# A change to a kernel

A Trainium2 kernel in raw Bass. Each change is traced through the code before it is run; then its result is given, and at the end why.

## The inputs

From the reference program:

~~~python
D_MODEL = 1024
BATCH = 1
SEQ = 512
DEPTH = 2
DEC_BATCH = 1
DEC_SEQ = 64
PAST_LEN = 256
CHUNK = 64
N_A = DEPTH // 2
N_B = DEPTH - N_A
A_HEADS = 16
Q_LORA = 384
KV_LORA = 256
NOPE_DIM = 64
ROPE_DIM = 32
V_DIM = 64
QK_DIM = NOPE_DIM + ROPE_DIM
ROPE_THETA = 10000.0
Q_BLOCK = 128
B_HEADS = 16
B_HEAD_DIM = D_MODEL // B_HEADS
LEFT_CHUNKS = 8
B_WINDOW = LEFT_CHUNKS * CHUNK
REL_CLIP = 128
P_HEADS = 8
N_KEYS = 128
N_EXPERTS = N_KEYS * N_KEYS
P_DKEY = 128
P_HALF = P_DKEY // 2
P_TOPK = 16
PEER_BLOCK = 128
NEG = -1e30
kernel_name = "yoco_mla_band_peer_stream_step"
_drawn_inputs = setup_inputs
def setup_inputs(seed: int = 0) -> dict:
    key = jax.random.key(seed)
    ks = iter(jax.random.split(key, 48))
    def nrm(shape, scale):
        return jax.random.normal(next(ks), shape, jnp.float32) * scale
    def gain(shape):
        return 1.0 + nrm(shape, 0.05)
    D = D_MODEL
    b_cache = min(B_WINDOW, PAST_LEN)
    return {
        "x_prompt": nrm((BATCH, SEQ, D), 1.0),
        "x_sample": nrm((DEC_BATCH, DEC_SEQ, D), 1.0),
        "c_prompt": nrm((BATCH, D), 1.0),
        "c_sample": nrm((DEC_BATCH, D), 1.0),
        "cache_a_ckv": nrm((N_A, DEC_BATCH, PAST_LEN, KV_LORA), 1.0),
        "cache_a_krope": nrm((N_A, DEC_BATCH, PAST_LEN, ROPE_DIM), 1.0),
        "cache_b_k": nrm((DEC_BATCH, b_cache, B_HEADS, B_HEAD_DIM), 1.0),
        "cache_b_v": nrm((DEC_BATCH, b_cache, B_HEADS, B_HEAD_DIM), 1.0),
        "ada_w": nrm((DEPTH, D, 6 * D), 0.5 * D ** -0.5),
        "ada_b": nrm((DEPTH, 6 * D), 0.02),
        "norm_mix_w": gain((DEPTH, D)),
        "norm_ffn_w": gain((DEPTH, D)),
        "a_w_in": nrm((N_A, D, Q_LORA + KV_LORA + ROPE_DIM), D ** -0.5),
        "a_q_lora_norm": gain((N_A, Q_LORA)),
        "a_kv_lora_norm": gain((N_A, KV_LORA)),
        "a_w_uq": nrm((N_A, Q_LORA, A_HEADS * QK_DIM), Q_LORA ** -0.5),
        "a_w_ukv": nrm((N_A, KV_LORA, A_HEADS * (NOPE_DIM + V_DIM)), KV_LORA ** -0.5),
        "a_q_norm": gain((N_A, QK_DIM)),
        "a_k_norm": gain((N_A, QK_DIM)),
        "a_w_o": nrm((N_A, A_HEADS * V_DIM, D), (A_HEADS * V_DIM) ** -0.5),
        "kv_ada_w": nrm((D, 2 * D), 0.5 * D ** -0.5),
        "kv_ada_b": nrm((2 * D,), 0.02),
        "kv_norm_w": gain((D,)),
        "b_w_kv": nrm((D, 2 * B_HEADS * B_HEAD_DIM), D ** -0.5),
        "b_k_norm": gain((B_HEAD_DIM,)),
        "b_w_q": nrm((N_B, D, B_HEADS * B_HEAD_DIM), D ** -0.5),
        "b_q_norm": gain((N_B, B_HEAD_DIM)),
        "b_rel_bias": nrm((N_B, B_HEADS, 2 * REL_CLIP + 1), 0.5),
        "b_w_o": nrm((N_B, B_HEADS * B_HEAD_DIM, D), (B_HEADS * B_HEAD_DIM) ** -0.5),
        "p_w_q": nrm((DEPTH, D, P_HEADS * P_DKEY), D ** -0.5),
        "p_subkeys": nrm((DEPTH, P_HEADS, 2, N_KEYS, P_HALF), P_HALF ** -0.5),
        "p_u": nrm((DEPTH, N_EXPERTS, D), D ** -0.5),
        "p_v": nrm((DEPTH, N_EXPERTS, D), P_HEADS ** -0.5),
    }
def setup_inputs(seed=0):
    import zlib
    import numpy as np
    out = dict(_drawn_inputs(seed))
    spreads = {}
    factors = {'cache_a_krope': 3.75,
     'norm_ffn_w': 2.802,
     'a_q_lora_norm': 8.0,
     'a_q_norm': 8.0,
     'a_k_norm': 8.0,
     'b_q_norm': 8.0,
     'b_rel_bias': 2.943}
    for name, (base, spread) in spreads.items():
        noise = np.random.default_rng([zlib.crc32(name.encode()), seed]).standard_normal(out[name].shape)
        drawn = base * np.exp(spread * noise) if base else spread * noise
        out[name] = __import__('jax').numpy.asarray(drawn.astype(out[name].dtype))
    for name, factor in factors.items():
        out[name] = (out[name] * factor).astype(out[name].dtype)
    return out
~~~

## The kernel

This version passes the check below. Parts that the changes do not touch are left out, as marked.

~~~python
from contextlib import ExitStack
import numpy as np
import concourse.bass as bass
from concourse import mybir
F32 = mybir.dt.float32
U32 = mybir.dt.uint32
ALU = mybir.AluOpType
ACT = mybir.ActivationFunctionType
AX = mybir.AxisListType
D = 1024
C = D // 128
SEQ = 512
DEC = 64
PAST = 256
CHUNK = 64
HEADS = 16
# ... lines 17 to 21 left out
QK = NOPE + ROPE
VD = 64
LAT = Q_LORA + KV_LORA + ROPE
BD = 64
REL = 128
PH = 8
# ... lines 28 to 33 left out
TILES = 5
PT = SEQ // 128
ROWS = [128] * PT + [DEC]
MODS = 14
# ... lines 38 to 46 stand in the diff
STRIDE = 32
# ... lines 48 to 50 left out
FIRST = 4
STRIP = 512
ORDER = [PT] + list(range(PT))
GATES = [0, 1, 1, 1, 1, 2, 3, 3, 3, 3]
# ... lines 55 to 60 left out
def build(nc, a, o):
    ctx = ExitStack()
    with ctx:
        def sb(name, n, parts=128, dt=F32):
            return ctx.enter_context(nc.sbuf_tensor(name, [parts, n], dt))
        sem_names = {}
        def sem(name):
            if name not in sem_names:
                sem_names[name] = ctx.enter_context(nc.semaphore(name))
            return sem_names[name]
        X = sb("X", TILES * D)
        G = sb("G", 2 * D)
        A = sb("A", 43936)
# ... lines 74 to 86 left out
        P = ctx.enter_context(nc.psum_tensor("P", [128, 8, 512], F32))
        xt = [X[:, t * D:(t + 1) * D] for t in range(TILES)]
        G_mix, G_ffn = G[:, 0:D], G[:, D:2 * D]
# ... lines 90 to 107 left out
        xn = A[:, 31520:32544]
# ... lines 109 to 131 left out
        gate = [A[:, 43680 + 128 * b:43808 + 128 * b] for b in range(2)]
# ... lines 133 to 139 stand in the diff
        past_kr = A[:, 30784:30784 + 2 * ROPE].rearrange("p (b n) -> p b n", b=2)
        w_in = matrix(0, LAT, C)
        w_uq = matrix(C * LAT, HEADS * QK, 3)
        w_ukv = matrix(9984, 2 * D, 2)
        lat = A[:, 14368:15040]
        latT = [A[:, at:at + 640].rearrange("p (c n) -> p c n", c=5) for at in (15040, 15680)]
# ... lines 146 to 156 left out
        modTv = modT[:, :].rearrange("p (s j c) -> p s j c", s=2, j=MODS)
        gainv = gain[:, :].rearrange("p (s n c) -> p s n c", s=2, n=5)
        normv = normw[:, :].rearrange("p (n c) -> p n c", n=5)
        SHIFT = {"mix0": 0, "ffn0": 3, "mix1": 6, "ffn1": 9, "kv": 12}
# ... lines 161 to 167 stand in the diff
                norms.append(("mid", ORDER[stage - MIDDLE]))
# ... lines 169 to 198 stand in the diff
        def emptied(kind, i, x):
            if kind == "xn":
                return ("half_modulated", i + 1) if x == 0 else ("hT_ready", norm_at["mix0", ORDER[i]] + 1)
            name, parts = {"keys": ("k_copied", 2), "values": ("v_copied", 2), "lat": ("lat_copied", 2), "latT": ("latents_copied", 2),
# ... lines 203 to 206 left out
        mod_dram = scratch("mod_scratch", 2, MODS, D)
# ... lines 208 to 217 left out
        def mods_of(lo, hi):
            if lo < 1:
# ... lines 220 to 230 stand in the diff
            if not has_middle(stage):
# ... lines 232 to 241 left out
        def row_slot(u, i):
# ... lines 243 to 245 left out
            b, turn = i % (V_SLOTS + U_SLOTS), i // (V_SLOTS + U_SLOTS)
# ... lines 247 to 265 left out
        def pull(side, n=1):
            for _ in range(n):
                next(side, None)
        block = ctx.enter_context(nc.Block())
        @block.sync
        def _(sp):
            def load(dst, src, name, **kw):
# ... lines 273 to 307 stand in the diff
            load(rope[:, :], a["rope"], "const_loaded")
            load(qkw[:, :], a["qkw"].partition_broadcast(128), "const_loaded")
            load(normv, a["norms"].rearrange("n (p c) -> p n c", c=C), "const_loaded")
            load(iota[:, :], a["iota"], "const_loaded")
# ... lines 312 to 328 stand in the diff
                def keys(g):
                    pair = C * u + g
                    if pair >= 2:
                        sp.wait_ge(sem("scores_ready"), 2 * (pair - 1))
# ... lines 333 to 381 left out
                for g in range(C):
                    if g + 2 < C:
                        keys(g + 2)
                    if g + 1 < C:
                        if layer == 1 and g + 2 < C:
# ... lines 387 to 397 stand in the diff
                    if c == 3:
                        sp.wait_ge(sem("out_chunks"), C)
                    elif c >= 4:
                        sp.wait_ge(sem("pq_chunks"), c - 3)
                    load(mid_ring[c % 4], a["p_w_q"][0].rearrange("(p c) n -> p c n", c=C)[:, c, :], f"mid{c % 4}_loaded")
                sp.wait_ge(sem("pq_multiplied"), 2)
            def projections_stored(blocks):
                sp.wait_ge(sem("vA_stored"), 16 * blocks)
# ... lines 406 to 410 left out
            def middle(i):
# ... lines 412 to 427 left out
                sp.wait_ge(sem("bkT_copied"), i + 1)
                load(kB_dram[0][:, :, rows_of(t)].rearrange("g p n -> p g n") if t < PT else kB_dram[1].rearrange("g p n -> p g n"),
                     kTst[:, :, 0:r], "kB_stored")
                sp.wait_ge(sem("bqT_copied"), i + 1)
                load(qB_dram[t, :, :, 0:r].rearrange("g p n -> p g n"), qTst[:, :, 0:r], "qB_stored")
                for name in ("bk_stored", "bv_stored", "vB_stored", "kB_stored", "qB_stored"):
# ... lines 434 to 441 stand in the diff
            load(o["bv_s"][0:PAST - DEC, :], a["past_v"][DEC:PAST, :], "kept_past_stored")
            for u in range(1, UNITS):
                layer, k = place(u)
                if k == 1:
                    sp.wait_ge(sem("mixed"), u)
# ... lines 447 to 479 left out
        def _(pe):
# ... lines 481 to 486 left out
            def turn_norm(kind, t):
                r, b0 = ROWS[t], NORM_BANK[kind]
                pe.wait_ge(sem("xn_ready"), norm_at[kind, t] + 1)
                for c in range(C):
                    ins = pe.transpose(P[:, b0 + c // 4, (c % 4) * 128:(c % 4) * 128 + r], xn[0:r, c:D:C], ident[0:r, 0:r])
                ins.then_inc(sem("xn_turned"), 1)
# ... lines 493 to 503 stand in the diff
                    for c in (2 * h, 2 * h + 1):
# ... lines 505 to 507 left out
                    ins.then_inc(sem("ada_used"), 1)
                    yield
            def block_rows(n):
                kind, k = KEYS_A[n]
                return ROWS[k] if kind == "new" else 128
            def bank(*use):
                for last in before[use]:
                    name, count = emptied(*last)
# ... lines 516 to 519 left out
            def multiply_keys(n, half):
                r = block_rows(n)
                if n < 2:
                    pe.wait_ge(sem("past_lat_loaded"), 32)
# ... lines 524 to 531 stand in the diff
                ins.then_inc(sem("keys_multiplied"), 1)
            def multiply_values(n, half):
                r, b = block_rows(n), bank("values", n, half)
                for c in range(2):
                    ins = pe.matmul(P[0:r, b, :], latents_of(n, c), w_ukv[:, c, D + 512 * half:D + 512 * half + 512], start=(c == 0), stop=(c == 1))
                ins.then_inc(sem("v_multiplied"), 1)
# ... lines 538 to 544 stand in the diff
                ins.then_inc(sem("xn_turned" if half else "half_turned"), 1)
            def multiply_latents(i, x):
                t = ORDER[i]
                r, (lo, hi) = ROWS[t], ((0, Q_LORA), (Q_LORA, LAT))[x]
                pe.wait_ge(sem("hT_ready"), norm_at["mix0", t] + 1)
                pe.wait_ge(sem("w_in_loaded"), 16)
# ... lines 551 to 554 left out
            def turn_latents(i, x):
                r = ROWS[ORDER[i]]
                pe.wait_ge(sem("latents_normed"), i + 1)
                b = bank("latT", i, x)
                for n, c in enumerate(((0, 1, 2), (3, 4))[x]):
                    ins = pe.transpose(P[:, b, n * 128:n * 128 + r], lat[0:r, c * 128:(c + 1) * 128], ident[0:r, 0:r])
                ins.then_inc(sem("latents_turned"), 1)
            def multiply_queries(i, x):
                r = ROWS[ORDER[i]]
                pe.wait_ge(sem("w_uq_loaded"), 16)
                pe.wait_ge(sem("latents_copied"), 2 * i + 2)
                b = bank("q", i, x)
                for c in range(3):
                    ins = pe.matmul(P[0:r, b, 0:384], latT[i % 2][:, c, 0:r], w_uq[:, c, 384 * x:384 * x + 384], start=(c == 0), stop=(c == 2))
                ins.then_inc(sem("q_multiplied"), 1)
# ... lines 570 to 573 left out
            def turn_queries(i):
                pe.wait_ge(sem("q_normed"), i + 1)
                for x in range(4):
                    turn_heads("qT", x, qn_r, ROWS[ORDER[i]], bank("qT", i, x), "q_turned")
            def turn_keys(n):
# ... lines 579 to 585 stand in the diff
                multiply_keys(n, 1)
                yield
                for half in range(2):
# ... lines 589 to 604 stand in the diff
                        multiply_queries(now, x)
                    if x % 2 == 1:
                        yield
                if new:
# ... lines 609 to 634 stand in the diff
                        pe.wait_ge(sem(name), k + 1)
                for i in range(HEADS + 3):
                    n = u * HEADS + i
                    if i < HEADS:
                        pair = n // 2
                        pe.wait_ge(sem(f"keys{pair % 2}_loaded"), keys_loaded(pair))
# ... lines 641 to 774 left out
            def middle(i):
# ... lines 776 to 799 left out
# ... lines 800 to 813 stand in the diff
                    pull(steps.get(x, iter(())))
            pe.wait_ge(sem("qT_copied"), 4 * TILES)
            pe.wait_ge(sem("keysT_copied"), 4 * len(KEYS_A))
# ... lines 817 to 843 left out
        def _(act):
# ... lines 845 to 864 left out
            def block(n):
                kind, k = KEYS_A[n]
                return (0, k) if kind == "new" and k < PT else (1, k if kind == "past" else 2)
            def block_rows(n):
                kind, k = KEYS_A[n]
                return ROWS[k] if kind == "new" else 128
            def copy_raw_keys(n, half):
                r = block_rows(n)
                act.wait_ge(sem("keys_multiplied"), 2 * n + half + 1)
                if n and not half:
                    act.wait_ge(sem("keys_turned"), 4 * n)
                act.copy(kn_r.rearrange("p (h e) -> p h e", h=HEADS)[0:r, 8 * half:8 * half + 8, 0:NOPE],
                         P[0:r, bank_of("keys", n, half), :].rearrange("p (h e) -> p h e", h=8)).then_inc(sem("k_copied"), 1)
            def square_keys(n):
                r = block_rows(n)
# ... lines 880 to 887 stand in the diff
# ... lines 888 to 890 left out
                for half in range(2):
                    act.wait_ge(sem("v_multiplied"), 2 * n + half + 1)
                    act.copy(Vst[0:r, 512 * half:512 * half + 512], P[0:r, bank_of("values", n, half), :]).then_inc(sem("v_copied"), 1)
                act.wait_ge(sem("v_copied"), 2 * n + 2)
                store(vA_dram[s][:, 0:r, b, :].rearrange("g p n -> p g n"), Vst[0:r, :].rearrange("p (g n) -> p g n", g=C), "vA_stored")
            def modulate_rows(i, half):
# ... lines 897 to 907 left out
            def rms_keys(n):
                r = block_rows(n)
                act.wait_ge(sem("keys_squares_summed"), n + 1)
                act.activation(stat[0:r, 48:64], stat[0:r, 32:48], ACT.Sqrt, scale=1.0 / QK, bias=eps[0:r, :]).then_inc(sem("keys_rms"), 1)
            def copy_keys(n):
                r, (s, b) = block_rows(n), block(n)
                for x in range(4):
                    half = x // 2
# ... lines 916 to 923 stand in the diff
                        act.wait_ge(sem("keysT_copied"), 4 * n + x + 1)
# ... lines 925 to 932 stand in the diff
                    act.wait_ge(sem("latents_multiplied"), 2 * i + x + 1)
                    act.copy(lat[0:r, lo:hi], P[0:r, bank_of("lat", i, x), 0:hi - lo]).then_inc(sem("lat_copied"), 1)
            def rms_latents(i):
                r = ROWS[ORDER[i]]
                act.wait_ge(sem("lat_copied"), 2 * i + 2)
                act.activation(T1[0:r, 0:Q_LORA], lat[0:r, 0:Q_LORA], ACT.Square, accum_out=stat[0:r, 2:3])
                step(act.activation(T1[0:r, Q_LORA:Q_LORA + KV_LORA], lat[0:r, Q_LORA:Q_LORA + KV_LORA], ACT.Square, accum_out=stat[0:r, 3:4]))
                act.activation(stat[0:r, 4:5], stat[0:r, 2:3], ACT.Sqrt, scale=1.0 / Q_LORA, bias=eps[0:r, :])
                act.activation(stat[0:r, 5:6], stat[0:r, 3:4], ACT.Sqrt, scale=1.0 / KV_LORA, bias=eps[0:r, :]).then_inc(sem("latents_rms"), 1)
            def copy_latents(i):
# ... lines 943 to 950 left out
            def copy_raw_queries(i, x):
                r = ROWS[ORDER[i]]
                act.wait_ge(sem("q_multiplied"), 4 * i + x + 1)
                if i and x == 0:
                    act.wait_ge(sem("q_turned"), 4 * i)
                act.copy(qn_r[0:r, 384 * x:384 * x + 384], P[0:r, bank_of("q", i, x), 0:384]).then_inc(sem("q_copied"), 1)
# ... lines 957 to 963 stand in the diff
                act.wait_ge(sem("q_squares_summed"), i + 1)
                act.activation(stat[0:r, 80:96], stat[0:r, 64:80], ACT.Sqrt, scale=1.0 / QK, bias=eps[0:r, :]).then_inc(sem("q_rms"), 1)
            def copy_queries(i):
                t = ORDER[i]
                r = ROWS[t]
                for x in range(4):
# ... lines 970 to 976 stand in the diff
                        act.wait_ge(sem("qT_copied"), 4 * i + x + 1)
                        store(qA_dram[t, 8 * half:8 * half + 8, :, 0:r].rearrange("h p n -> p h n"), staged[half][0:QK, :, 0:r], f"qA{half}_stored")
            def project(n):
                now, ahead = n - 2, n - 1
# ... lines 981 to 1015 left out
# ... lines 1016 to 1024 stand in the diff
# ... lines 1025 to 1138 left out
            def project_rest():
                for n in range(EARLY, len(KEYS_A)):
                    yield from project(n)
            def choose_exps(k):
# ... lines 1143 to 1152 stand in the diff
                    pull(steps.get(x, iter(())))
# ... lines 1154 to 1177 left out
        def _(dve):
# ... lines 1179 to 1182 left out
            def divide(kind, t):
                r, i = ROWS[t], norm_at[kind, t]
                dve.wait_ge(sem("rms_ready"), i + 1)
                step(dve.reciprocal(stat[0:r, 6:7], stat[0:r, 1:2]))
                dve.tensor_scalar(xn[0:r, :], xt[t][0:r, :], stat[0:r, 6:7], None, ALU.mult).then_inc(sem("xn_ready"), 1)
# ... lines 1188 to 1211 left out
# ... lines 1212 to 1218 stand in the diff
                dve.wait_ge(sem(name), 16 * 2 * turns)
                for kind in kinds:
                    for s in range(2):
                        ins = dve.scalar_tensor_tensor(gainv[:, s, NORM[kind], :], modTv[:, s, SCALE[kind], :], 1.0, normv[:, NORM[kind], :], ALU.add, ALU.mult)
                return ins
            def sum_key_squares(n):
                kind, k = KEYS_A[n]
# ... lines 1226 to 1234 left out
            def norm_keys(n):
                kind, k = KEYS_A[n]
                r = ROWS[k] if kind == "new" else 128
                kr = lat[0:r, 640:672] if kind == "new" else past_kr[:, n, :]
# ... lines 1239 to 1246 stand in the diff
                step(dve.tensor_tensor(kn[0:r, :, :], kn[0:r, :, :], bc(qkw[0:r, QK:2 * QK].unsqueeze(1), [r, HEADS, QK]), ALU.mult))
                tile = (k if k < PT else 2) if kind == "new" else k
                rotate(kn, r, tile).then_inc(sem("keys_normed"), 1)
            def norm_latents(i):
                r = ROWS[ORDER[i]]
                dve.wait_ge(sem("latents_rms"), i + 1)
                step(dve.reciprocal(stat[0:r, 4:6], stat[0:r, 4:6]))
                dve.scalar_tensor_tensor(lat[0:r, 0:Q_LORA], lat[0:r, 0:Q_LORA], stat[0:r, 4:5], rows_r[0:r, 0:Q_LORA], ALU.mult, ALU.mult)
                dve.scalar_tensor_tensor(lat[0:r, Q_LORA:640], lat[0:r, Q_LORA:640], stat[0:r, 5:6], rows_r[0:r, Q_LORA:640], ALU.mult, ALU.mult)\
                   .then_inc(sem("latents_normed"), 1)
            def sum_query_squares(i):
                r = ROWS[ORDER[i]]
                dve.wait_ge(sem("q_squared"), i + 1)
                dve.tensor_reduce(stat[0:r, 64:80], T1[0:r, 0:HEADS * QK].rearrange("p (h e) -> p h e", h=HEADS), AX.X, ALU.add).then_inc(sem("q_squares_summed"), 1)
            def norm_queries(i):
                t = ORDER[i]
# ... lines 1263 to 1274 stand in the diff
                now, ahead = n - 2, n - 1
# ... lines 1276 to 1283 left out
                        gains(("mix0",), "mods0_loaded").then_inc(sem("mix_gains_ready"), 1)
# ... lines 1285 to 1292 left out
                yield
# ... lines 1294 to 1309 stand in the diff
                for i in range(HEADS + 1):
# ... lines 1311 to 1319 left out
                    if i < HEADS:
# ... lines 1321 to 1326 left out
                        else:
# ... lines 1328 to 1331 left out
                            dve.wait_ge(sem(f"strip{m % 4}_loaded"), 16 * (m // 4 + 1))
                            dve.tensor_tensor_reduce(probs[n % 2][0:r, 0:nk], P[0:r, n % 2, 0:nk], strips[m % 4][0:r, 0:nk], -1.0, -LOWEST,
                                                     ALU.add, ALU.min, peak).then_inc(sem("max_ready"), 1)
                    yield
# ... lines 1336 to 1342 stand in the diff
# ... lines 1343 to 1508 left out
            def middle(i):
# ... lines 1510 to 1523 left out
                yield from head_norm(r, i, "bq", 2, 64, qn_b, rows_r[:, 0:BD])
# ... lines 1525 to 1546 stand in the diff
                    pull(steps.get(x, iter(())))
# ... lines 1548 to 1587 left out
        def _(pool):
# ... lines 1589 to 1596 left out
            def gather_v(layer, k, i):
# ... lines 1598 to 1600 left out
                row, name, _ = row_slot(u, i)
# ... lines 1602 to 1614 left out
# ... lines 1615 to 1620 stand in the diff
                ckv, kr = (o["ckv_p"][128 * t:128 * t + 128, :], o["kr_p"][128 * t:128 * t + 128, :]) if t < PT else (o["ckv_s"], o["kr_s"])
                pool.dma_start(ckv, lat[0:r, Q_LORA:Q_LORA + KV_LORA]).then_inc(sem("lat_stored"), 16)
                pool.dma_start(kr, lat[0:r, 640:672]).then_inc(sem("lat_stored"), 16)
# ... lines 1624 to 1695 left out
~~~

## The check

Each version is built for the chip and then run in the instruction-level simulator with its race detector on. The run must end, and the outputs must be finite and agree with the reference within bounds. A version can fail by a data race, a semaphore race, a deadlock, NaN or inf, wrong values, a read of memory that it has not written, or a refusal by the build. The simulator fills memory that was never written with NaN and refuses most reads of bytes that still belong to an earlier tile.

## Change 1, to the kernel above

~~~diff
--- before.py
+++ after.py
@@ -38,9 +38,9 @@
 ADA_BLOCK = 512
 ADA_BLOCKS = MODS * D // ADA_BLOCK
 ADA_GROUPS = ADA_BLOCKS // 4
-PIECES = [2, 2, 4]
 EARLY = 3
-RAMP = ["llllllQlll" + "aal" * 7 + "a" * 7, "spsssss", "ccp" * 8 + "e" + "ccp" * 7 + "cp" * 5 + "e" + "cp" * 3,
+RAMP = ["ll" + "AAAlAAlAAA" + "BBBBlBBlBB" + "lClClClClCl", "aalal" * 7 + "ll", "ssssLsLsL",
+        "ccp" * 8 + "e" + "ccp" * 6 + "cp" * 7 + "e" + "cp" * 3,
         "bdp" * 9 + "bbd" * 6 + "t" + "rdddrdddrdddrdddrdddr", "kkddh" * 8 + "f" + "kkddh" * 8 + "kkkfddhkkk" + "hhhh"]
 U_SLOTS = 4
 V_SLOTS = 8
@@ -133,7 +133,6 @@
         Y = P[:, 6:8, :]
         placed_row = P[:, 4:6, :].rearrange("p b n -> p (b n)")
         ada_w = [A[:, at:at + 4096].rearrange("p (q n) -> p q n", q=4) for at in (25920, 39712, 35616)]
-        late_w = [ada_w[2], ada_w[1]]
         csT = cs[:, :].rearrange("p (c s) -> p c s", c=C)
         first_mods, early_mods, late_mods = A[:, 30848:30848 + ADA_BLOCK], G[:, 0:2 * ADA_BLOCK], A[:, 33568:33568 + 2 * ADA_BLOCK]
         pastT = A[:, 30272:30784].rearrange("p (c n) -> p c n", c=2)
@@ -161,7 +160,7 @@
         SCALE = {k: v + 1 for k, v in SHIFT.items()}
         GATE = {"mix0": 2, "ffn0": 5, "mix1": 8, "ffn1": 11}
         NORM = {"mix0": 0, "mix1": 1, "ffn0": 2, "ffn1": 3, "kv": 4}
-        norms = [("mix0", t) for t in ORDER[:2]] + [("ffn0", ORDER[0])] + [("mix0", t) for t in ORDER[2:]]
+        norms = [("mix0", ORDER[0]), ("ffn0", ORDER[0])] + [("mix0", t) for t in ORDER[1:]]
         for stage in range(UNITS - 1):
             norms.append((f"ffn{(stage + 1) // TILES}", ORDER[(stage + 1) % TILES]))
             if MIDDLE <= stage < MIDDLE + TILES:
@@ -169,30 +168,33 @@
         norm_at = {x: i for i, x in enumerate(norms)}
         NORM_BANK = {"ffn0": 0, "mid": 0, "ffn1": 0}
         KEYS_A = [("past", 0), ("past", 1), ("new", PT)] + [("new", t) for t in range(PT)]
-        uses = []
-        for n in range(len(KEYS_A)):
+        def parts(kind, i, n):
+            return [(kind, i, x) for x in range(n)]
+        uses = parts("keys", 0, 2) + parts("values", 0, 2) + parts("keysT", 0, 4) + parts("keys", 1, 2)
+        uses += [("xn", 0, 0), ("values", 1, 0), ("xn", 0, 1), ("values", 1, 1)] + parts("lat", 0, 2)
+        uses += parts("latT", 0, 2) + parts("keysT", 1, 4) + parts("q", 0, 4) + parts("keys", 2, 2) + parts("values", 2, 2)
+        uses += parts("qT", 0, 4) + parts("keysT", 2, 4)
+        sample_uses = len(uses)
+        uses += parts("xn", 1, 2) + parts("lat", 1, 2) + parts("latT", 1, 2)
+        for n in range(EARLY, len(KEYS_A)):
             now, ahead = n - 2, n - 1
-            uses += [("keys", n, 0), ("keys", n, 1)]
-            if 0 <= ahead < TILES:
+            uses += parts("keys", n, 2)
+            if ahead < TILES:
                 uses += [("xn", ahead, 0), ("values", n, 0), ("xn", ahead, 1), ("values", n, 1)]
             else:
-                uses += [("values", n, 0), ("values", n, 1)]
+                uses += parts("values", n, 2)
             if now >= 2:
-                uses += [("qT", now - 1, x) for x in range(4)]
-            if 0 <= ahead < TILES:
-                uses += [("lat", ahead, 0), ("lat", ahead, 1)]
-            if now >= 0:
-                uses += [("q", now, x) for x in range(4)]
-            if 0 <= ahead < TILES:
-                uses += [("latT", ahead, 0), ("latT", ahead, 1)]
-            uses += [("keysT", n, x) for x in range(4)]
-            if now == 0:
-                uses += [("qT", 0, x) for x in range(4)]
-        uses += [("qT", TILES - 1, x) for x in range(4)]
+                uses += parts("qT", now - 1, 4)
+            if ahead < TILES:
+                uses += parts("lat", ahead, 2)
+            uses += parts("q", now, 4)
+            if ahead < TILES:
+                uses += parts("latT", ahead, 2)
+            uses += parts("keysT", n, 4)
+        uses += parts("qT", TILES - 1, 4)
         banks, before = {}, {}
         for i, x in enumerate(uses):
-            cycle = (4, 5, 6, 7) if i < uses.index(("qT", 0, 0)) else (4, 5) if x[:2] == ("qT", 0) else (6, 7)
-            banks[x] = cycle[i % len(cycle)]
+            banks[x] = i % 6 if i < sample_uses else 6 + i % 2
             before[x] = [y for y in uses[:i] if banks[y] == banks[x]][-1:]
         def bank_of(*use):
             return banks[use]
@@ -220,11 +222,17 @@
                 return first_mods
             return early_mods[:, ADA_BLOCK * (lo - 1):ADA_BLOCK * (hi - 1)] if lo < EARLY else late_mods[:, ADA_BLOCK * ((lo - EARLY) % 2):ADA_BLOCK * ((hi - EARLY - 1) % 2 + 1)]
         def mods_bank(g):
-            return 3 if g < EARLY else 6 + g % 2
+            return 6 + g % 2
         def piece_slot(p):
-            if p < 4 * EARLY:
-                return ada_w[p % 3], f"ada_w{p % 3}_loaded", 16 * (p // 3 + 1)
-            return late_w[p % 2], f"ada_w{p % 2}_loaded", 16 * (4 * EARLY // 3 + (p - 4 * EARLY) // 2 + 1)
+            slots = [q % 3 if q < 9 else 1 + (q + 1) % 2 for q in range(p + 1)]
+            return ada_w[slots[p]], f"ada_w{slots[p]}_loaded", 16 * slots.count(slots[p])
+        def ada_b(lo, hi, q):
+            return a["ada_b"].rearrange("(g q n) -> q g n", q=4, n=ADA_BLOCK)[q][lo:hi]
+        def mod_rows(lo, hi, q):
+            return mod_dram.rearrange("s j n -> s (j n)").rearrange("s (g q n) -> s q g n", q=4, n=ADA_BLOCK)[:, q, lo:hi, :]
+        def piece_rows(p):
+            g, c = p // 4, 2 * ADA_BLOCK * (p % 4)
+            return a["ada_w"][4 * g:4 * g + 4].rearrange("b p n -> p b n")[:, :, c:c + 2 * ADA_BLOCK]
         def has_middle(stage):
             return MIDDLE <= stage < MIDDLE + TILES
         def pulls(stage, m):
@@ -273,35 +281,22 @@
                 sp.dma_start(dst, src, **kw).then_inc(sem(name), 16)
             def rows_of(t):
                 return slice(t * 128, (t + 1) * 128)
-            ada_b = a["ada_b"].rearrange("(g q n) -> q g n", q=4, n=ADA_BLOCK)
-            mod_rows = mod_dram.rearrange("s j n -> s (j n)").rearrange("s (g q n) -> s q g n", q=4, n=ADA_BLOCK)
             def biases_of_mods(lo, hi, name):
                 for q in range(4):
                     load(mods_of(lo, hi)[32 * q:32 * q + 2, :].rearrange("s (g n) -> s g n", n=ADA_BLOCK),
-                         ada_b[q][lo:hi].partition_broadcast(2), name)
-            def pieces(lo, hi):
-                for p in range(lo, hi):
-                    if 3 <= p < 4 * EARLY:
-                        sp.wait_ge(sem("ada_used"), p - 2)
-                    elif p >= 4 * EARLY:
-                        sp.wait_ge(sem("ada_used"), p - 1)
-                    g, c = p // 4, 2 * ADA_BLOCK * (p % 4)
-                    dst, name, _ = piece_slot(p)
-                    load(dst, a["ada_w"][4 * g:4 * g + 4].rearrange("b p n -> p b n")[:, :, c:c + 2 * ADA_BLOCK], name)
-            def pass_mods(lo, hi, name, turn=1):
+                         ada_b(lo, hi, q).partition_broadcast(2), name)
+            def pass_mods(lo, hi, name):
                 sp.wait_ge(sem("mods_summed"), hi)
                 for q in range(4):
-                    load(mod_rows[:, q, lo:hi, :], mods_of(lo, hi)[32 * q:32 * q + 2, :].rearrange("s (g n) -> s g n", n=ADA_BLOCK), f"{name}_stored")
-                sp.wait_ge(sem(f"{name}_stored"), 16 * 4 * turn)
+                    load(mod_rows(lo, hi, q), mods_of(lo, hi)[32 * q:32 * q + 2, :].rearrange("s (g n) -> s g n", n=ADA_BLOCK), f"{name}_stored")
+                sp.wait_ge(sem(f"{name}_stored"), 16 * 4)
                 for s in range(2):
                     load(modTv[:, s, 2 * lo:2 * hi, :], mod_dram[s, 2 * lo:2 * hi, :].rearrange("j (p c) -> p j c", c=C), f"{name}_loaded")
             load(cT[:, 0:2 * C].rearrange("p (s c) -> p s c", s=2), a["c"].rearrange("s (p c) -> p s c", c=C), "c_loaded")
-            pieces(0, 3)
             sp.wait_ge(sem("cleared"), 4)
             biases_of_mods(0, 1, "biases_loaded")
             load(ident[:, :], a["ident"], "const_loaded")
             load(xt[PT][0:DEC, :], a["xs"], "xs_loaded")
-            pieces(3, 4)
             load(pastT, a["past_ckvT"].rearrange("(c p) n -> p c n", c=2), "past_lat_loaded")
             load(past_kr, a["past_kr"].rearrange("(b p) n -> p b n", b=2), "past_lat_loaded")
             load(w_ukv, a["w_ukv"].rearrange("(c p) n -> p c n", c=2), "w_ukv_loaded")
@@ -312,17 +307,12 @@
             load(masks[:, :], a["masks"], "const_loaded")
             load(rows_r[:, :], a["lora"].partition_broadcast(128), "const_loaded")
             load(w_in, a["w_in"].rearrange("(p c) n -> p c n", c=C), "w_in_loaded")
+            load(w_uq, a["w_uq"].rearrange("(c p) n -> p c n", c=3), "w_uq_loaded")
             pass_mods(0, 1, "mods0")
             biases_of_mods(1, EARLY, "biases_loaded")
-            pieces(4, 6)
-            load(w_uq, a["w_uq"].rearrange("(c p) n -> p c n", c=3), "w_uq_loaded")
+            biases_of_mods(EARLY, EARLY + 2, "biases_loaded")
             for t in range(PT):
                 load(xt[t], a["xp"][rows_of(t), :], "x_loaded")
-            pieces(6, 4 * EARLY)
-            pass_mods(1, EARLY, "mods1")
-            load(G_mix, mod_dram[1, GATE["mix0"], :].partition_broadcast(128), "mix_gate_loaded")
-            biases_of_mods(EARLY, EARLY + 2, "biases_loaded")
-            pieces(4 * EARLY, 4 * EARLY + 11)
             def attention(layer, k):
                 t, u = ORDER[k], unit(layer, k)
                 r, nk, s = ROWS[t], keys_of(t), seq_of(t)
@@ -387,11 +377,6 @@
                             biases(g + 2)
                         values(g + 1)
                     out_rows(g)
-                    if u == 0 and g == 0:
-                        pass_mods(EARLY, EARLY + 2, "mods2")
-                        biases_of_mods(EARLY + 2, ADA_GROUPS, "biases_loaded")
-                    if u == 0 and g < 5:
-                        pieces(4 * EARLY + 11 + g, 4 * EARLY + 12 + g)
             def rows_of_selection():
                 sp.wait_ge(sem("values_summed"), HEADS)
                 for c in range(C):
@@ -434,8 +419,9 @@
                     sp.wait_ge(sem(name), 16 * (i + 1))
                 sp.wait_ge(sem("mid_chunks"), n0 + 3 * C)
             projections_stored(3)
+            sp.wait_ge(sem("ada_used"), 7)
             attention(0, 0)
-            pass_mods(EARLY + 2, ADA_GROUPS, "mods2", 2)
+            sp.wait_ge(sem("ada_used"), 4 * ADA_GROUPS)
             load(skT, a["skT"][0], "skT_loaded")
             rows_of_selection()
             load(o["bk_s"][0:PAST - DEC, :], a["past_k"][DEC:PAST, :], "kept_past_stored")
@@ -493,11 +479,7 @@
             def mod_pieces(lo, hi):
                 for p in range(lo, hi):
                     g, h = p // 4, p % 4
-                    if h == 0 and 0 < g < EARLY:
-                        pe.wait_ge(sem("mods_summed"), g)
-                    elif h == 0 and g == EARLY:
-                        pe.wait_ge(sem("keysT_copied"), 4 * EARLY)
-                    elif h == 0 and g >= EARLY + 2:
+                    if h == 0 and g >= 2:
                         pe.wait_ge(sem("mods_summed"), g - 1)
                     slot, name, count = piece_slot(p)
                     pe.wait_ge(sem(name), count)
@@ -524,8 +506,6 @@
                     pe.wait_ge(sem("w_ukv_loaded"), 16)
                 else:
                     pe.wait_ge(sem("latents_copied"), 2 * (n - 1))
-                    if n == EARLY and half == 0:
-                        pe.wait_ge(sem("mods_summed"), ADA_GROUPS)
                 b = bank("keys", n, half)
                 for c in range(2):
                     ins = pe.matmul(P[0:r, b, :], latents_of(n, c), w_ukv[:, c, 512 * half:512 * half + 512], start=(c == 0), stop=(c == 1))
@@ -538,7 +518,11 @@
             def turn_rows(i, half):
                 t = ORDER[i]
                 r = ROWS[t]
+                if i == 0:
+                    pe.wait_ge(sem("const_loaded"), 16 * 7)
                 pe.wait_ge(sem("xn_ready"), norm_at["mix0", t] + 1)
+                if i == 1 and half == 0:
+                    pe.wait_ge(sem("mods_summed"), ADA_GROUPS)
                 b = bank("xn", i, half)
                 for c in range(4):
                     ins = pe.transpose(P[:, b, c * 128:c * 128 + r], xn[0:r, 4 * half + c:D:C], ident[0:r, 0:r])
@@ -579,7 +563,7 @@
                 pe.wait_ge(sem("keys_normed"), n + 1)
                 for x in range(4):
                     turn_heads("keysT", x, kn_r, block_rows(n), bank("keysT", n, x), "keys_turned")
-            def project(n, pieces, each):
+            def project(n):
                 now, ahead = n - 2, n - 1
                 new = 0 <= ahead < TILES
                 multiply_keys(n, 0)
@@ -589,16 +573,13 @@
                     if new:
                         turn_rows(ahead, half)
                     multiply_values(n, half)
-                pull(pieces, each - each // 2)
                 yield
                 if now >= 2:
                     turn_queries(now - 1)
-                pull(pieces, each // 2)
                 yield
                 if new:
                     multiply_latents(ahead, 0)
                     multiply_latents(ahead, 1)
-                pull(pieces, each - each // 2)
                 yield
                 for x in range(4):
                     if now >= 0:
@@ -609,26 +590,45 @@
                     turn_latents(ahead, 0)
                     turn_latents(ahead, 1)
                 yield
+                if n == 0:
+                    pe.wait_ge(sem("const_loaded"), 16 * 7)
                 turn_keys(n)
-                pull(pieces, each // 2)
                 yield
                 if n == len(KEYS_A) - 1:
                     turn_queries(TILES - 1)
                     yield
+            def project_sample():
+                for x in range(4):
+                    multiply_queries(0, x)
+                yield
+                multiply_keys(2, 0)
+                multiply_keys(2, 1)
+                yield
+                multiply_values(2, 0)
+                multiply_values(2, 1)
+                yield
+                turn_queries(0)
+                yield
+                turn_keys(2)
+                yield
+            def latents_of_first_tile():
+                turn_rows(1, 0)
+                turn_rows(1, 1)
+                yield
+                multiply_latents(1, 0)
+                multiply_latents(1, 1)
+                yield
+                turn_latents(1, 0)
+                turn_latents(1, 1)
+                yield
             pe.wait_ge(sem("c_ready"), 1)
-            pieces = mod_pieces(0, 4 * ADA_GROUPS)
-            pull(pieces, 4)
-            pe.wait_ge(sem("const_loaded"), 16 * 7)
-            for n in range(EARLY):
-                for _ in project(n, pieces, PIECES[n] // 2):
-                    pass
             def attention(layer, k):
                 t, u = ORDER[k], unit(layer, k)
                 r, nk, bl = ROWS[t], keys_of(t), blocks_of(t)
                 if u:
                     pe.wait_ge(sem("scores_copied"), u)
                 else:
-                    pe.wait_ge(sem("mods_summed"), EARLY)
+                    pe.wait_ge(sem("keysT_copied"), 4 * EARLY)
                     pe.wait_ge(sem("qT_copied"), 4)
                 if layer == 1:
                     for name in ("bkT_copied", "bqT_copied", "bv_copied"):
@@ -800,14 +800,12 @@
                 yield
             def project_rest():
                 for n in range(EARLY, len(KEYS_A)):
-                    yield from project(n, iter(()), 0)
-            def queries_of_sample():
-                turn_queries(0)
-                yield
+                    yield from project(n)
             def rows_of_experts():
                 turn_experts(0, 0)
                 yield
-            steps = {"l": pieces, "Q": queries_of_sample(), "a": attention(0, 0), "s": select(0, 0), "p": project_rest(), "b": attention(0, 1),
+            steps = {"l": mod_pieces(0, 4 * ADA_GROUPS), "A": project(0), "B": project(1), "C": project_sample(), "L": latents_of_first_tile(),
+                     "a": attention(0, 0), "s": select(0, 0), "p": project_rest(), "b": attention(0, 1),
                      "t": rows_of_experts(), "r": select(0, 1), "h": attention(0, 2)}
             for part in RAMP:
                 for x in part:
@@ -880,8 +878,8 @@
                 act.wait_ge(sem("k_copied"), 2 * n + 2)
                 if n:
                     act.wait_ge(sem("keys_squares_summed"), n)
-                if n >= 3:
-                    act.wait_ge(sem("q_squares_summed"), n - 2)
+                if n >= 2:
+                    act.wait_ge(sem("q_squares_summed"), max(n - 2, 1))
                 act.activation(T1[0:r, 0:D].rearrange("p (h e) -> p h e", h=HEADS), kn_r.rearrange("p (h e) -> p h e", h=HEADS)[0:r, :, 0:NOPE],
                                ACT.Square).then_inc(sem("keys_squared"), 1)
             def copy_values(n):
@@ -916,8 +914,8 @@
                     act.wait_ge(sem("keys_turned"), 4 * n + x + 1)
                     if x % 2 == 0 and n:
                         act.wait_ge(sem(f"kA{half}_stored"), 16 * n)
-                        if n >= 3:
-                            act.wait_ge(sem(f"qA{half}_stored"), 16 * (n - 2))
+                        if n >= 2:
+                            act.wait_ge(sem(f"qA{half}_stored"), 16 * max(n - 2, 1))
                     act.copy(staged[half][0:QK, 4 * (x % 2):4 * (x % 2) + 4, 0:r],
                              P[0:QK, bank_of("keysT", n, x), :].rearrange("p (h n) -> p h n", h=4)[:, :, 0:r]).then_inc(sem("keysT_copied"), 1)
                     if x % 2 == 1:
@@ -925,8 +923,8 @@
                         store(kA_dram[s][8 * half:8 * half + 8, :, 128 * b:128 * b + r].rearrange("h p n -> p h n"), staged[half][0:QK, :, 0:r], f"kA{half}_stored")
             def copy_raw_latents(i):
                 r = ROWS[ORDER[i]]
-                act.wait_ge(sem("keys_normed"), i + 2)
                 if i:
+                    act.wait_ge(sem("keys_normed"), i + 2)
                     act.wait_ge(sem("lat_stored"), 32 * i)
                     act.wait_ge(sem("latents_turned"), 2 * i)
                 for x, (lo, hi) in enumerate(((0, Q_LORA), (Q_LORA, LAT))):
@@ -957,7 +955,7 @@
             def square_queries(i):
                 r = ROWS[ORDER[i]]
                 act.wait_ge(sem("q_copied"), 4 * i + 4)
-                act.wait_ge(sem("keys_normed"), i + 3)
+                act.wait_ge(sem("keys_normed"), i + 3 if i else 2)
                 act.activation(T1[0:r, 0:HEADS * QK], qn_r[0:r, :], ACT.Square).then_inc(sem("q_squared"), 1)
             def rms_queries(i):
                 r = ROWS[ORDER[i]]
@@ -970,7 +968,7 @@
                     half = x // 2
                     act.wait_ge(sem("q_turned"), 4 * i + x + 1)
                     if x % 2 == 0:
-                        act.wait_ge(sem(f"kA{half}_stored"), 16 * (i + 3))
+                        act.wait_ge(sem(f"kA{half}_stored"), 16 * (i + 3 if i else 2))
                     act.copy(staged[half][0:QK, 4 * (x % 2):4 * (x % 2) + 4, 0:r],
                              P[0:QK, bank_of("qT", i, x), :].rearrange("p (h n) -> p h n", h=4)[:, :, 0:r]).then_inc(sem("qT_copied"), 1)
                     if x % 2 == 1:
@@ -1016,9 +1014,33 @@
                 if n == len(KEYS_A) - 1:
                     copy_queries(TILES - 1)
                     yield
-            for n in range(EARLY):
-                for _ in project(n):
-                    pass
+            def project_sample():
+                for x in range(4):
+                    copy_raw_queries(0, x)
+                square_queries(0)
+                yield
+                rms_queries(0)
+                copy_raw_keys(2, 0)
+                copy_raw_keys(2, 1)
+                square_keys(2)
+                yield
+                copy_values(2)
+                rms_keys(2)
+                yield
+                copy_queries(0)
+                yield
+                copy_keys(2)
+                yield
+            def latents_of_first_tile():
+                squares("mix0", ORDER[1])
+                modulate_rows(1, 0)
+                modulate_rows(1, 1)
+                yield
+                copy_raw_latents(1)
+                rms_latents(1)
+                yield
+                copy_latents(1)
+                yield
             def attention(layer, k):
                 t, u = ORDER[k], unit(layer, k)
                 r, nk, bl = ROWS[t], keys_of(t), blocks_of(t)
@@ -1143,10 +1165,7 @@
                 for group in range(2):
                     choose_exp(0, k, group)
                     yield
-            def queries_of_sample():
-                copy_queries(0)
-                yield
-            steps = {"Q": queries_of_sample(), "a": attention(0, 0), "s": select(0, 0), "p": project_rest(), "e": choose_exps(0), "b": attention(0, 1),
+            steps = {"A": project(0), "B": project(1), "C": project_sample(), "L": latents_of_first_tile(), "a": attention(0, 0), "s": select(0, 0), "p": project_rest(), "e": choose_exps(0), "b": attention(0, 1),
                      "r": select(0, 1), "f": choose_exps(1), "h": attention(0, 2)}
             for part in RAMP:
                 for x in part:
@@ -1212,7 +1231,10 @@
             dve.tensor_tensor(csT[:, :, 0:2], cT[:, 0:2 * C].rearrange("p (s c) -> p c s", s=2),
                               cT[:, 2 * C:4 * C].rearrange("p (s c) -> p c s", s=2), ALU.mult).then_inc(sem("c_ready"), 1)
             def sum_mods(g):
-                dve.wait_ge(sem("biases_loaded"), 16 * 4 * (1 if g < 1 else 2 if g < EARLY else 3 if g < EARLY + 2 else 4))
+                if g < EARLY + 2:
+                    dve.wait_ge(sem("biases_loaded"), 16 * 4 * (1 if g < 1 else 3))
+                else:
+                    dve.wait_ge(sem("last_biases_loaded"), 16 * 4)
                 dve.wait_ge(sem("ada_used"), 4 * (g + 1))
                 dve.tensor_tensor(mods_of(g, g + 1), P[:, mods_bank(g), :], mods_of(g, g + 1), ALU.add).then_inc(sem("mods_summed"), 1)
             def gains(kinds, name, turns=1):
@@ -1239,8 +1261,8 @@
                 kn = kn_r.rearrange("p (h e) -> p h e", h=HEADS)
                 dve.wait_ge(sem("keys_rms"), n + 1)
                 step(dve.reciprocal(stat[0:r, 48:64], stat[0:r, 48:64]))
-                if n >= 3:
-                    dve.wait_ge(sem("q_normed"), n - 2)
+                if n >= 2:
+                    dve.wait_ge(sem("q_normed"), max(n - 2, 1))
                 inv = stat[0:r, 48:64].unsqueeze(2)
                 dve.tensor_tensor(kn[0:r, :, 0:NOPE], kn[0:r, :, 0:NOPE], bc(inv, [r, HEADS, NOPE]), ALU.mult)
                 step(dve.tensor_tensor(kn[0:r, :, NOPE:QK], bc(kr.unsqueeze(1), [r, HEADS, ROPE]), bc(inv, [r, HEADS, ROPE]), ALU.mult))
@@ -1263,12 +1285,11 @@
                 r = ROWS[t]
                 dve.wait_ge(sem("q_rms"), i + 1)
                 step(dve.reciprocal(stat[0:r, 80:96], stat[0:r, 80:96]))
-                dve.wait_ge(sem("keys_normed"), i + 3)
+                dve.wait_ge(sem("keys_normed"), i + 3 if i else 2)
                 qn = qn_r.rearrange("p (h e) -> p h e", h=HEADS)
                 step(dve.tensor_tensor(qn[0:r, :, :], qn[0:r, :, :], bc(stat[0:r, 80:96].unsqueeze(2), [r, HEADS, QK]), ALU.mult))
                 step(dve.tensor_tensor(qn[0:r, :, :], qn[0:r, :, :], bc(qkw[0:r, 0:QK].unsqueeze(1), [r, HEADS, QK]), ALU.mult))
                 rotate(qn, r, t if t < PT else 2).then_inc(sem("q_normed"), 1)
-            sum_mods(0)
             dve.wait_ge(sem("const_loaded"), 16 * 7)
             step(dve.tensor_scalar(qkw[:, 0:QK], qkw[:, 0:QK], float(QK) ** -0.5, None, ALU.mult))
             def project(n):
@@ -1294,16 +1315,26 @@
                 if now >= 0:
                     sum_query_squares(now)
                 yield
-                if 1 <= n < EARLY:
-                    sum_mods(n)
                 yield
                 if n == len(KEYS_A) - 1:
                     norm_queries(TILES - 1)
                     yield
-            for n in range(EARLY):
-                for _ in project(n):
-                    pass
-            step(gains(("ffn0",), "mods1_loaded"))
+            def project_sample():
+                sum_query_squares(0)
+                yield
+                norm_queries(0)
+                sum_key_squares(2)
+                yield
+                norm_keys(2)
+                yield
+                yield
+                yield
+            def latents_of_first_tile():
+                divide("mix0", ORDER[1])
+                yield
+                norm_latents(1)
+                yield
+                yield
             def attention(layer, k):
                 t, u = ORDER[k], unit(layer, k)
                 r, nk = ROWS[t], keys_of(t)
@@ -1336,7 +1367,10 @@
                 for _ in range(3):
                     yield
                 dve.wait_ge(sem("out_chunks"), C * (u + 1))
-                dve.wait_ge(sem("mix_gate_loaded"), 16 * (GATES[u] + 1))
+                if GATES[u]:
+                    dve.wait_ge(sem("mix_gate_loaded"), 16 * GATES[u])
+                else:
+                    dve.wait_ge(sem("first_gate_loaded"), 16)
                 step(dve.tensor_tensor(xn[0:r, :].rearrange("p (b n) -> p b n", b=2), P[0:r, 4:6, :],
                                        G_mix[0:r, :].rearrange("p (b n) -> p b n", b=2), ALU.mult))
                 dve.tensor_tensor(xt[t][0:r, :], xt[t][0:r, :], xn[0:r, :], ALU.add).then_inc(sem("mixed"), 1)
@@ -1525,22 +1559,23 @@
             def project_rest():
                 for n in range(EARLY, len(KEYS_A)):
                     yield from project(n)
-            def late_mods_summed():
-                for p in range(4 * EARLY, 4 * ADA_GROUPS):
+            def all_mods_summed():
+                for p in range(4 * ADA_GROUPS):
                     if p % 4 == 3:
                         sum_mods(p // 4)
                     yield
-            def queries_of_sample():
-                norm_queries(0)
-                yield
             def rows_of_experts():
                 list_rows(0, 0)
                 yield
+            def prepare_first():
+                step(gains(("ffn0",), "mods1_loaded"))
+                yield from prepare(0, 0)
             def first_dots():
                 for j in range(COLS[ORDER[0]]):
                     dot(0, 0, j)
                     yield
-            steps = {"l": late_mods_summed(), "Q": queries_of_sample(), "a": attention(0, 0), "s": prepare(0, 0), "p": project_rest(), "c": choose(0, 0),
+            steps = {"l": all_mods_summed(), "A": project(0), "B": project(1), "C": project_sample(), "L": latents_of_first_tile(),
+                     "a": attention(0, 0), "s": prepare_first(), "p": project_rest(), "c": choose(0, 0),
                      "b": attention(0, 1), "t": rows_of_experts(), "r": prepare(0, 1), "d": first_dots(), "k": choose(0, 1), "h": attention(0, 2)}
             for part in RAMP:
                 for x in part:
@@ -1615,6 +1650,37 @@
             pool.memset(first_mods, 0.0).then_inc(sem("cleared"), 1)
             pool.memset(early_mods, 0.0).then_inc(sem("cleared"), 1)
             pool.memset(late_mods, 0.0).then_inc(sem("cleared"), 1)
+            def load(dst, src, name):
+                pool.dma_start(dst, src).then_inc(sem(name), 16)
+            def store_mods(lo, hi, name):
+                pool.wait_ge(sem("mods_summed"), hi)
+                for q in range(4):
+                    load(mod_rows(lo, hi, q), mods_of(lo, hi)[32 * q:32 * q + 2, :].rearrange("s (g n) -> s g n", n=ADA_BLOCK), f"{name}_stored")
+            def load_mods(lo, hi, name, turn=1):
+                pool.wait_ge(sem(f"{name}_stored"), 16 * 4 * turn)
+                for s in range(2):
+                    load(modTv[:, s, 2 * lo:2 * hi, :], mod_dram[s, 2 * lo:2 * hi, :].rearrange("j (p c) -> p j c", c=C), f"{name}_loaded")
+            for p in range(4 * ADA_GROUPS):
+                if p == 4:
+                    pool.wait_ge(sem("w_in_loaded"), 16)
+                if p >= 3:
+                    pool.wait_ge(sem("ada_used"), p - 2 if p < 9 else p - 1)
+                slot, name, _ = piece_slot(p)
+                load(slot, piece_rows(p), name)
+                if p == 13:
+                    store_mods(1, EARLY, "mods1")
+                elif p == 14:
+                    load_mods(1, EARLY, "mods1")
+                    load(G_mix, mod_dram[1, GATE["mix0"], :].partition_broadcast(128), "first_gate_loaded")
+                elif p == 21:
+                    store_mods(EARLY, EARLY + 2, "mods2")
+                elif p == 22:
+                    load_mods(EARLY, EARLY + 2, "mods2")
+                    for q in range(4):
+                        load(mods_of(EARLY + 2, ADA_GROUPS)[32 * q:32 * q + 2, :].rearrange("s (g n) -> s g n", n=ADA_BLOCK),
+                             ada_b(EARLY + 2, ADA_GROUPS, q).partition_broadcast(2), "last_biases_loaded")
+            store_mods(EARLY + 2, ADA_GROUPS, "mods2")
+            load_mods(EARLY + 2, ADA_GROUPS, "mods2", 2)
             for i, t in enumerate(ORDER):
                 r = ROWS[t]
                 pool.wait_ge(sem("latents_normed"), i + 1)
~~~

### Trace

1. Inventory, in diff order.
- `RAMP` is rewritten and `PIECES` and `late_w` go.
- `norms` moves ("ffn0", first) ahead of ("mix0", `ORDER[1]`).
- `uses` gets banks 0-5 for the sample and 6-7 after it.
- `mods_bank` becomes 6 + g % 2 and `piece_slot` gets a new slot sequence.
- SP loses the pieces and later `pass_mods` calls, gains earlier biases and `w_uq`, and waits on `ada_used` at 7 and 28.
- PE waits move to `turn_rows`, `turn_keys` and attention; `project_sample` and `latents_of_first_tile` are added.
- ACT and DVE get staging, `T1`, `kn_r` and `qn_r` counts for the new order.
- `sum_mods` uses `last_biases_loaded`, and the first gate uses `first_gate_loaded`.
- Pool issues the 28 pieces and passes the later mods.

2. Step counts. `ADA_GROUPS` is 28 / 4 = 7, so there are 28 pieces. The `l` letters are 2 + 2 + 2 + 6 = 12 in the first string and 14 + 2 in the second: 28. Attention had 14 + 7 = 21 `a` and now has 3 × 7 = 21. `s` stays 6, `c` stays 38, and `p` is 24 + 9 = 33. PE `project` yields after keys, values, queries turned, latents, x = 1, x = 3, latents turned and keys turned: 8, matching 8 `A` and 8 `B`. `project_rest` is 4 × 8 + 1 = 33. `C` is 5 and `L` is 3, as in all three engines' new generators. Parts of the ACT and DVE `project` are left out, so their yields cannot be counted fully.

3. Do piece slots overwrite unread weights? Pieces 0 to 8 use slots 0,1,2 in turn, then piece 9 uses slot 1, 10 slot 2, 11 slot 1. Piece 3 waits for `ada_used` 1 and piece 8 for 6, freeing piece 5. Piece 9 waits for 8, freeing piece 7. Piece 10 waits for 9, freeing piece 8. Piece 27 waits for 26, freeing piece 25. `slots.count` gives the matching load totals. Slot 0 is last read by piece 6, and SP's wait for 7 covers that before attention(0, 0).

4. Mod banks. Group 0 uses bank 6, group 1 bank 7, and group 2 bank 6 after `mods_summed` 1. Group 5 waits for 4, which frees bank 7 from group 3; group 6 waits for 5. After the sample, `turn_rows(1, 0)` waits for 7 before a projection takes bank 6 or 7. No mod sum can remain there.

5. Sample banks. The list has 38 uses. PE order in project(1) is keys, xn with values, lat, latT, keysT, as listed. Then come q at 22-25, keys(2) at 26-27, values(2) at 28-29, qT at 30-33 and keysT(2) at 34-37. For q(0, 0), bank 4, the earlier user is index 16, latT(0, 0). For qT(0, 2), bank 2, it is index 26, keys(2, 0), copied by ACT in its second `C`. The last user of each bank is qT x = 2, 3 or keysT(2): banks 2,3,4,5,0,1. Attention waits for `keysT_copied` 12 and `qT_copied` 4, so each bank is covered explicitly.

6. Could the start deadlock? Pool clears the mods, then issues pieces 0-3 as used. At piece 4 it waits for `w_in_loaded`, which SP issues before `pass_mods(0, 1)`. SP then waits for `mods_summed` 1. DVE sums group 0 at its fourth `l`, after five `A` steps, and PE reaches piece 3 after the same five. Only the eighth `A` on PE needs `keys_normed`. The condition around `gains(("mix0",), "mods0_loaded")` is left out; its deep nesting follows `now, ahead`, and first-tile work belongs to project(1), after the sum. No printed line puts it earlier.

7. Later passes. Piece 11 is the last `l` of the first string. Pool issues piece 13 and then waits for `mods_summed` 3, which needs pieces up to 11 only. At piece 21 it waits for 5, needing piece 19. The final store waits for 7, with all 28 pieces issued. Bias totals: SP loads 64, then after `mods_summed` 1 loads 128 more; `sum_mods(1)` wants 192. Group 0's wait for 64 cannot be met by later loads, since SP issues them only after group 0 is summed. The last biases overwrite `late_mods` only after `mods2_stored` 64, and have their own name.

8. Gate. `G_mix` shares bytes with `early_mods`. Its load follows `load_mods(1, EARLY)`, which waits for all 64 of `mods1_stored`, so both sums and stores are finished. DVE waits for `first_gate_loaded` 16, and later units wait for `16 * GATES[u]`, one load fewer on the old name. The visible later SP reload sits behind `mixed`, which comes after the first gate. DRAM mod rows are therefore ordered through that chain.

9. New order of `T1` and staging. `square_queries(0)` waits for `keys_normed` 2; `square_keys(2)` waits for `q_squares_summed` 1. DVE executes the query sum before the key sum. `norm_keys(2)` waits for `q_normed` 1, executed one step earlier. `copy_queries(0)` waits for kA stores at 32, then `copy_keys(2)` waits for qA at 16. For n = 3, max(1, 1) leaves the old count.

10. The removed `keys_normed` wait for latents 0. Can `rms_latents(0)` overwrite `T1` still read by DVE? It writes columns 0:640. The key sum of n = 1 must be done; `rms_keys(1)` waits for `keys_squares_summed` 2, but its place in ACT's `project` is left out. `square_keys` already writes 0:1024 after a query sum without `q_normed`, so a rotation temporary there is not indicated. `lat` has no earlier reader, because keys 0 and 1 use `past_kr`. The question stays small.

11. `L` inside `select`. `norm_at` is mix0 first 0, ffn0 1, mix0 second 2. `prepare_first` divides ffn0 in the earlier `s` steps, then `L` divides the second tile, so `xn_ready` 3 matches. `copy_raw_latents(1)` waits for `keys_normed` 3, `lat_stored` 32 and `latents_turned` 2; pool reaches the stores after its pieces, all consumed before `L`. The hT reuse guard in `modulate_rows` is left out. PE's turn comes after four `s` steps; the Trainium skill's TensorE page says matmuls complete in program order, so readers issued earlier are finished.

12. `prepare_first` executes `gains` with `step` before the divide, so the ffn0 gains precede everything fed by `xn_ready`. PE's `ident` reads keep a `const_loaded` 112 wait.

13. Forecast: every printed count and bank closes. The riskiest new access is the sample's banks 0-5 against attention, closed by `keysT_copied` 12 with `qT_copied` 4. The residual doubt is the unseen hT and `T1` guards, which would show as a data race. A pass is the likelier result.

Verdict before the run: it passes the check (chance of passing: 76 in 100).

### Result

The version passed the check. It also gave the right result on a Trainium2 chip.

## Why change 1 passed

A near version failed with a semaphore race:

~~~text
SemaphoreRace: DVE (I-11446) waits for semaphore $102 biases_loaded >= 128, which can be met by SP (I-79) (incremented it to 80), SP (I-80) (incremented it to 96), SP (I-81) (incremented it to 112), SP (I-82) (incremented it to 128) and also by SP (I-83) (incremented it to 144), SP (I-84) (incremented it to 160), SP (I-85) (incremented it to 176), SP (I-86) (incremented it to 192): on hardware the wait may pass after either.
~~~

From that version to this one:

~~~diff
--- before.py
+++ after.py
@@ -1233,5 +1233,5 @@
             def sum_mods(g):
                 if g < EARLY + 2:
-                    dve.wait_ge(sem("biases_loaded"), 16 * 4 * (1 if g < 1 else 2 if g < EARLY else 3))
+                    dve.wait_ge(sem("biases_loaded"), 16 * 4 * (1 if g < 1 else 3))
                 else:
                     dve.wait_ge(sem("last_biases_loaded"), 16 * 4)
@@ -1368,5 +1368,8 @@
                     yield
                 dve.wait_ge(sem("out_chunks"), C * (u + 1))
-                dve.wait_ge(sem("mix_gate_loaded"), 16 * (GATES[u] + 1))
+                if GATES[u]:
+                    dve.wait_ge(sem("mix_gate_loaded"), 16 * GATES[u])
+                else:
+                    dve.wait_ge(sem("first_gate_loaded"), 16)
                 step(dve.tensor_tensor(xn[0:r, :].rearrange("p (b n) -> p b n", b=2), P[0:r, 4:6, :],
                                        G_mix[0:r, :].rearrange("p (b n) -> p b n", b=2), ALU.mult))
@@ -1669,5 +1672,5 @@
                 elif p == 14:
                     load_mods(1, EARLY, "mods1")
-                    load(G_mix, mod_dram[1, GATE["mix0"], :].partition_broadcast(128), "mix_gate_loaded")
+                    load(G_mix, mod_dram[1, GATE["mix0"], :].partition_broadcast(128), "first_gate_loaded")
                 elif p == 21:
                     store_mods(EARLY, EARLY + 2, "mods2")
~~~

The fragile place is the shared count `biases_loaded`. SP issues four bias DMAs for group 0, bringing the total to 64. After `pass_mods(0, 1, "mods0")` it issues two batches of four back to back, for groups 1-2 and 3-4, bringing it to 192. `sum_mods` now waits for `16 * 4 * (1 if g < 1 else 3)`: 64 or 192. The 192 needs every DMA of both batches. The 64 can be met only by the first four, because SP issues the rest after `mods_summed` 1.

The near version waited for 128 when g was 1 or 2. Its message names that wait: SP (I-79) to (I-82) can meet it, and so can (I-83) to (I-86), so later loads can fill the count while an earlier one is missing. The deciding rule is the message's: a wait that different increments can meet is refused when the increments it did not count are ordered neither after the wait nor after those it counted. The Trainium skill's DMA page gives the hardware reason: engines finish independently, and DMAs in flight on one semaphore can satisfy a threshold before the earlier one has landed. The old kernel's 128 was safe because SP issued the third batch only after `pass_mods(1, EARLY, "mods1")`, which waited for `mods_summed` 3. The change moves that batch forward on the same semaphore, and here the threshold moves too. The last batch has its own name, `last_biases_loaded`. The other lines that differ give the first gate load its own name, `first_gate_loaded`; the message does not name that semaphore. The chip result is reported as right.

The trace in hindsight. The forecast was right. Step 7 decided it: 64 for the first batch, "128 more" after `mods_summed` 1, and a wait for 192; recounted, 12 loads of 16 give 192. It gives the reason 64 is unambiguous, and 192 is the full total. Steps 2, 6, 10 and 11 leaned on left-out lines: the yields of the ACT and DVE `project`, the place of `gains(("mix0",), ...)`, the place of `rms_keys`, the body of `prepare` and the hT guard. Step 10's view of the rotation temporary was a guess. The pass settles for the checker the open doubts about `T1` and hT; the right chip result shows no harm in the reported run.

To carry over. When a change issues DMA batches back to back that were once separated by a wait, recount every threshold on their shared semaphore: one short of the total in flight can be met by the later batch's increments.
